# A change to a kernel

A Trainium2 kernel in raw Bass. Each change is traced through the code before it is run; then its result is given, and at the end why.

## The inputs

From the reference program:

~~~python
D_MODEL = 1024
BATCH = 1
SEQ = 256
DEPTH = 2
CHUNK = 64
Q_BLOCK = 128
HEAD_DIM = 64
D_MIX = D_MODEL
A_HEADS = 6
A_LEFT_CHUNKS = 8
A_REL_MAX = 128
A_NUM_REL = CHUNK + A_REL_MAX
B_HEADS = 5
IDX_HEADS = 8
IDX_DIM = 32
TOPK_MAX = 256
C_HEADS = 5
C_Q_RANK = 384
C_KV_RANK = 256
C_NOPE = 64
C_ROPE = 32
C_V = 64
D_FF = 2816
ROPE_THETA = 10000.0
EPS = 1e-6
NEG = -1e30
A_W = A_HEADS * HEAD_DIM
B_W = B_HEADS * HEAD_DIM
C_W = C_HEADS * C_V
IN_SIZES = (A_W, A_W, A_W, B_W, B_W, B_W, IDX_HEADS * IDX_DIM, IDX_DIM, IDX_HEADS,
            C_Q_RANK, C_KV_RANK, C_ROPE)
D_IN = 3 * A_W + 3 * B_W + IDX_HEADS * IDX_DIM + IDX_DIM + IDX_HEADS + C_Q_RANK + C_KV_RANK + C_ROPE
DEPTH_2 = 1
CTX_LEN = 256
GRID_W = 64
ML_WIDTH = D_MODEL // 2
ML_HEADS = 4
ML_HEAD_DIM = ML_WIDTH // ML_HEADS
ML_CHUNK = 128
GLA_WIDTH = D_MODEL - ML_WIDTH
GLA_HEADS = 4
GLA_DV = GLA_WIDTH // GLA_HEADS
GLA_KEY_WIDTH = GLA_WIDTH // 2
GLA_DK = GLA_KEY_WIDTH // GLA_HEADS
GLA_RANK = 16
def setup_inputs(seed=0):
    out = dict(first_inputs(seed))
    for name, value in second_inputs(seed + 1).items():
        if name != "x":
            out[name + "_2"] = value
    return out
def setup_inputs(seed=0):
    import zlib
    import numpy as np
    out = dict(_drawn_inputs(seed))
    spreads = {}
    factors = {'a_rel_bias': 3.405,
     'c_q_norm': 8.0,
     'c_kv_norm': 6.835,
     'ffn2_norm': 3.423,
     'b_mod_2': 2.813,
     'norm1_g_2': 7.836,
     'ml_norm_g_2': 64.0,
     'gla_alpha_b_2': 7.131,
     'gla_norm_g_2': 21.65,
     'norm2_g_2': 52.08,
     'norm_f_g_2': 8.463,
     'ml_conv_w_2': 6.406}
    for name, (base, spread) in spreads.items():
        noise = np.random.default_rng([zlib.crc32(name.encode()), seed]).standard_normal(out[name].shape)
        drawn = base * np.exp(spread * noise) if base else spread * noise
        out[name] = jnp.asarray(drawn.astype(out[name].dtype))
    for name, factor in factors.items():
        out[name] = (out[name] * factor).astype(out[name].dtype)
    return out
~~~

## The kernel

This version passes the check below. Parts that the changes do not touch are left out, as marked.

~~~python
import numpy as np
import concourse.bass as bass
from concourse import mybir
from contextlib import ExitStack
F32 = mybir.dt.float32
U32 = mybir.dt.uint32
F32R = mybir.dt.float32r
ALU = mybir.AluOpType
ACT = mybir.ActivationFunctionType
AX = mybir.AxisListType
NEG = -1e30
LOW = -3e38
EPS = 1e-6
class Queue:
    def __init__(self, sem, chained):
        self.sem, self.chained, self.n, self.items = sem, chained, 0, []
    def __call__(self, fn, *after, free=False):
# ... lines 18 to 20 left out
        self.items.append((after, fn, self.sem, 1))
        return (self.sem, self.n)
    def wait(self, *after):
        self.items.append((after, None, None, 0))
    def dma(self, fn, sem, *after):
        self.items.append((after, fn, sem, 16))
    def now(self):
        return (self.sem, self.n)
    def emit(self, engine):
        seen = {}
        for after, fn, sem, by in self.items:
# ... lines 32 to 37 left out
def build(nc, A, out, dbg, stop=None):
    ctx = ExitStack()
    with ctx:
# ... lines 41 to 44 left out
        PE = Queue(sem("s_pe"), False)
        V = Queue(sem("s_v"), True)
        S = Queue(sem("s_s"), True)
        G = Queue(sem("s_g"), True)
        SP = Queue(sem("s_sp"), False)
        outsem = sem("s_out")
        PB = [ctx.enter_context(nc.psum_tensor(f"PB{i}", [128, 512], F32)) for i in range(8)]
        def mm(o, l, r, st=True, sp=True):
            return lambda e: e.matmul(o, l, r, start=st, stop=sp)
        def P(ops, *after):
            def run(e):
                for f in ops:
                    x = f(e)
                return x
            return PE(run, *after)
        def barrier():
            now = [q.now() for q in (PE, V, S, G)]
            for q in (PE, V, S, G):
                q.wait(*[t for t in now if t[0] is not q.sem or q is not PE])
            return now
        NS, SLOT, BIGN = 5, 2240, 18460
        with (nc.sbuf_tensor("RAW", [128, NS * SLOT], F32) as RAW, nc.sbuf_tensor("HTF", [128, 8192], F32) as HTF,
              nc.sbuf_tensor("BIG", [128, BIGN], F32) as BIG, nc.sbuf_tensor("HIF", [128, NS * SLOT], F32) as HIF):
            pass
        LOWS = sb("LOWS", 128, NS * SLOT, dt=F32R)
        HTR = sb("HTR", 128, 8192, dt=F32R)
        BIGR = sb("BIGR", 128, BIGN, dt=F32R)
        HIGH = sb("HIGH", 128, NS * SLOT, dt=F32R)
        HTH = HTR[:, 0:4096].rearrange("p (k t) -> p k t", k=8)
        HTL = HTR[:, 4096:8192].rearrange("p (k t) -> p k t", k=8)
        X = sb("X", 128, 2, 1024)
        CST = sb("CST", 128, 768)
        IDENT, J, J8 = CST[:, 0:128], CST[:, 128:256], CST[:, 256:384]
        ROPE = CST[:, 384:768].rearrange("p (b n) -> p b n", b=2)
        COLS = sb("COLS", 128, 256)
        MODC = sb("MODC", 128, 64)
        CT = sb("CT", 128, 16)
        SM = sb("SM", 128, 256)
        ONES = sb("ONES", 128, 128)
        HALF = sb("HALF", 1, 128)
        NROW = sb("NROW", 1, 64)
        class Region:
            def __init__(self, base, at, end):
                self.base, self.at, self.end = base, at, end
            def __call__(self, *shape, parts=128):
                n = int(np.prod(shape))
                assert self.at + n <= self.end, (self.at, n, self.end)
                self.at += n
                return shaped(self.base[0:parts, self.at - n:self.at], shape)
        def shaped(v, shape):
            names = "abcd"[:len(shape)]
            if len(shape) > 1:
                v = v.rearrange("p (" + " ".join(names) + ") -> p " + " ".join(names),
                                **{k: s for k, s in zip(names[:-1], shape)})
            return v
        NX = NS + 2
        XAT = BIGN - 2 * SLOT * 2
        MEM = [(RAW, HIGH, LOWS, i * SLOT, i * SLOT) for i in range(NS)] + \
            [(BIG, BIGR, BIGR, XAT + i * SLOT, XAT + (2 + i) * SLOT) for i in range(2)]
        slot_sem = [sem(f"s_w{i}") for i in range(NX)]
        slot_n, last = [0] * NX, [None] * NX
# ... lines 106 to 113 stand in the diff
                self.sem, self.wide = slot_sem[i], wide
                self.size = int(np.prod(shape))
                assert self.size <= SLOT
                raw, high, low, a, c = MEM[i]
                self.raw, self.h, self.l = (shaped(m[:, x:x + self.size], shape)
                                            for m, x in ((raw, a), (high, c), (low, a)))
# ... lines 120 to 127 stand in the diff
                after = ()
                if t.before is not None:
                    if t.before.released is None:
                        return
                    after = t.before.released
                if t.i >= NS:
                    if t.wide not in extra:
# ... lines 135 to 140 left out
        def need(ahead=1):
            n = at["use"]
            at["use"] += 1
            while at["high"] < min(n + 2 + ahead, len(tiles)) and at["high"] < at["load"]:
                t = tiles[at["high"]]
                if t.split:
                    t.high = S((lambda t: lambda e: e.activation(t.h, t.raw, ACT.Copy))(t), t.arrived, free=True)
                at["high"] += 1
            while at["low"] < min(n + 1 + ahead, len(tiles)) and at["low"] < at["high"]:
                t = tiles[at["low"]]
                t.ready = t.arrived
                if t.split:
                    t.ready = V((lambda t: lambda e: e.tensor_tensor(t.l, t.raw, t.h.bitcast(F32), ALU.subtract))(t),
                                t.high, free=True)
                at["low"] += 1
            assert at["low"] > n, n
            return tiles[n]
# ... lines 158 to 164 left out
        def load_once(name, dst, src, *after):
            if name not in once:
                once[name] = [sem("s_" + name), 0]
            s = once[name]
            s[1] += 16
            SP.dma(lambda e: e.dma_start(dst, src), s[0], *after)
            return (s[0], s[1])
        def dump(name, view, *after):
            if name in dbg:
                SP.dma(lambda e: e.dma_start(dbg[name], view), outsem, *after)
                dumped[0] += 16
                for q in (PE, V, S, G):
                    q.wait((outsem, dumped[0]))
# ... lines 178 to 183 left out
        COL = {}
# ... lines 185 to 210 left out
        S.wait(cst, xin)
        ts = S(lambda e: e.activation(COLS[:, 192:208], COLS[:, 176:192], ACT.Silu), t)
        V(lambda e: e.tensor_copy(CT[:, :], COLS[:, 192:208]), ts)
        COND = CT[:, :].rearrange("p (w k) -> p w k", w=2)
        def col(name, i):
            c = COL[name] + i
            return COLS[:, c:c + 1]
        def rstd(views, n, dst, junk, *after):
            for i, v in enumerate(views):
                t = S((lambda v, i: lambda e: e.activation(junk[:, 0:n], v, ACT.Square,
                                                          accum_out=dst[:, i:i + 1]))(v, i), *after)
            k = len(views)
            V(lambda e: e.tensor_scalar(dst[:, 0:k], dst[:, 0:k], 1.0 / n, EPS, ALU.mult, ALU.add), t)
            t = V(lambda e: e.reciprocal(dst[:, 0:k], dst[:, 0:k]))
            t = S(lambda e: e.activation(dst[:, 0:k], dst[:, 0:k], ACT.Sqrt), t)
            return t
        def transposed(src, gain, toff=0, shift=None, banks=(4, 5, 6, 7), after=()):
            tok = None
            for j in range(4):
# ... lines 230 to 234 left out
                for k in range(2):
                    kc = 2 * j + k
                    hd, ld = HTH[:, kc, toff:toff + 256], HTL[:, kc, toff:toff + 256]
# ... lines 238 to 249 left out
                if shift is None:
                    for k in range(2):
                        kc = 2 * j + k
                        hd, ld = HTH[:, kc, toff:toff + 256], HTL[:, kc, toff:toff + 256]
# ... lines 254 to 258 left out
        def normed(hn, src, *after):
            t = rstd([src[:, b, :] for b in range(2)], 1024, SM[:, 0:2],
                     HTF[:, 0:1024] if hn is src else hn.rearrange("p b n -> p (b n)"), *after)
            for b in range(2):
                t = V((lambda b: lambda e: e.tensor_scalar(hn[:, b, :], src[:, b, :], SM[:, b:b + 1], None,
                                                          ALU.mult))(b), t)
            return t
# ... lines 266 to 271 stand in the diff
            wg = wg.rearrange("(k p) n -> p k n", p=128)
            wu = wu.rearrange("(k p) n -> p k n", p=128)
            wd = wd.rearrange("(f p) n -> p f n", p=128)
            wm = A["w_mod_2"][0].rearrange("(k p) n -> p k n", p=128)
            for j in range(11):
                phase = (l, which) if j > 1 else False
                plan(wg[:, :, j * 256:(j + 1) * 256], 8, 256, wide=phase)
# ... lines 279 to 283 left out
        def modulation(t, m, w, acc):
            a = acc[:, w, :]
            V(lambda e: e.tensor_scalar(a, t.raw[:, 0, :], COND[:, w, 0:1], None, ALU.mult), t.ready, PE.now())
            for k in range(1, 8):
                V((lambda k: lambda e: e.scalar_tensor_tensor(a, t.raw[:, k, :], COND[:, w, k:k + 1], a,
                                                             ALU.mult, ALU.add))(k))
            if w == (m < 8):
# ... lines 291 to 298 stand in the diff
            reg = Region(BIG, 0, BIGN)
            hn, sg, pr, acc = reg(2, 1024), reg(3, 256), reg(3, 256), reg(2, 256)
            ah = Region(BIGR, reg.at, BIGN)(3, 256)
            al = Region(BIGR, reg.at + 768, BIGN)(3, 256)
            name = f"ffn{which}_norm"
            assert reg.at + 1536 <= XAT
# ... lines 305 to 310 stand in the diff
            AH = 2
            pend = None
            def down(f):
                w = td[f // 2]
                c = f % 3
                ops = []
# ... lines 317 to 326 left out
            for f in range(22):
                c = f % 3
                if f % 2 == 0:
                    ws = [need(AH), need(AH)]
                bank = PB[4 + c]
                for s_ in range(2):
                    w = ws[s_]
                    q = slice((f % 2) * 128, (f % 2 + 1) * 128)
                    tk = P(mm3(bank[:, s_ * 256:(s_ + 1) * 256], [(w.h[:, k, q], w.l[:, k, q]) for k in range(8)],
                               [(HTH[:, k, 0:256], HTL[:, k, 0:256]) for k in range(8)]),
# ... lines 337 to 351 stand in the diff
                    if 3 <= j < 9:
                        tm, m = need(AH), MODS[l, which] + j - 3
                        pend = modulation(tm, m, 0, acc)
                    td[j] = need(AH)
                elif 3 <= f // 2 < 9 and m < 8:
                    pend = modulation(tm, m, 1, acc)
# ... lines 358 to 375 left out
        def transposes(jobs, banks, after):
            toks = []
            bank_free = {}
            for g in range(0, len(jobs), 4):
                bk = banks[(g // 4) % len(banks)]
                part = jobs[g:g + 4]
                ops = []
# ... lines 383 to 483 left out
        def hybrid(l):
# ... lines 485 to 500 left out
            now = barrier()
# ... lines 502 to 507 left out
            def latent_norms():
                V.wait(S.now())
# ... lines 510 to 518 left out
            def index_positions():
                V.wait(S.now(), PE.now())
# ... lines 521 to 629 left out
            beside = {3: [latent_norms], 4: [index_positions], 5: [latent_halves, index_columns],
                      7: [lambda: index_scores(1)],
                      8: [lambda: index_scores(0)],
                      9: [lambda: V.wait(S.now()), head_positions], 10: [rounds.pop(0) for _ in range(2)]}
# ... lines 634 to 669 left out
            S.wait(PE.now(), V.now())
            V.wait(PE.now())
# ... lines 672 to 691 left out
            for h in range(5):
                for b in range(2):
# ... lines 694 to 696 left out
                    units.append((BQ[r0:r0 + 64, h // 2, b * 128:(b + 1) * 128], BK[r0:r0 + 64, h // 2, 0:nk],
                                  [(0, nk, IDENT, SEL[:, b, 0:nk])],
                                  vs, O[:, b, 384 + h * 64:384 + (h + 1) * 64], 0.125, lambda: (tok["sel"],)))
            V.wait(*tt)
            S.wait(*tt)
            attend(units, pb, pt, rs, [lb, *tt], rounds)
            barrier()
# ... lines 704 to 713 stand in the diff
            prev = {}
            for j in range(4):
                w = need()
                for b in range(2):
                    bank = PB[4 + n % 4]
                    s = slice(b * 128, (b + 1) * 128)
                    tk = P(mm3(bank[:, 0:256], [(HTH[:, k, s], HTL[:, k, s]) for k in range(8)],
# ... lines 721 to 727 left out
                    prev[n] = V((lambda bank, xv: lambda e: e.tensor_tensor(xv, xv, bank[:, 0:256],
                                                                          ALU.add))(bank, xv), tk)
                    n += 1
                w.free(tk)
        def second():
            barrier()
            reg = Region(BIG, 0, BIGN)
            G1, G2 = reg(1024), reg(1024)
# ... lines 736 to 772 stand in the diff
            MO, GV, GR, GQ, GK = reg(2, 512), reg(4, 512), reg(2, 512), reg(2, 256), reg(2, 512)
            GLR = reg(512, parts=32)
            GT = SM[:, 0:64].rearrange("p (b g) -> p b g", b=4)
            barrier()
            V(lambda e: e.memset(VA[:, :, :, 128:129], 1.0))
            n = [0]
            prev = {}
            def project(prods, width, evac, arr, parts=128):
                m = n[0]
                bank = PB[m % 8]
# ... lines 783 to 788 left out
            def copy_to(dst, scale=1.0):
                def evac(q, src):
                    if q is V:
                        return lambda e: e.tensor_scalar(dst, src, scale, None, ALU.mult)
                    return lambda e: e.activation(dst, src, ACT.Copy, scale=scale)
                return evac
            def features(w, c0, m, nt, dst, scale=1.0):
                return project([((w.h[:, k, c0:c0 + m], w.l[:, k, c0:c0 + m]), (HTH[:, k, 0:nt], HTL[:, k, 0:nt]))
                                for k in range(8)], nt, copy_to(dst, scale),
                               w.ready, parts=m)
            def tokens(w, c0, m, b, dst):
                s = slice(b * 128, (b + 1) * 128)
                return project([((HTH[:, k, s], HTL[:, k, s]), (w.h[:, k, c0:c0 + m], w.l[:, k, c0:c0 + m]))
# ... lines 802 to 882 stand in the diff
            GP = tmp(4, 4, 8)
            V(lambda e: e.tensor_tensor(GT, GT, GB.unsqueeze(1).broadcast_to([128, 4, 16]), ALU.add), tb_)
# ... lines 885 to 889 left out
            barrier()
            ORD = [[2, 3, 0, 1], [3, 2, 1, 0]]
            ops = []
# ... lines 893 to 908 left out
            ts = S(lambda e: e.activation(lf, lf, ACT.Exp, scale=-1.0))
            V(lambda e: e.tensor_scalar(lf, lf, 1.0, None, ALU.add), ts)
            ts = S(lambda e: e.activation(lf, lf, ACT.Ln), V.now())
# ... lines 912 to 941 left out
            CP, NAT = tmp(4, 5, 8), tmp(4, 5, 8)
# ... lines 943 to 949 left out
            barrier()
            EE, ST, DGm = tmp(4, 128), tmp(4, 128), tmp(4, 128)
            CS = [tmp(4, 129), tmp(4, 129)]
            WVA = tmp(4, 129)
# ... lines 954 to 974 left out
            def outputs(d, c):
# ... lines 976 to 989 left out
                for p in range(2):
# ... lines 991 to 994 left out
                    ts = S((lambda p: lambda e: e.activation(PS1.rearrange("p h t -> p (h t)"),
# ... lines 996 to 1021 left out
                outputs(d, 3)
            dump("HM", HM.rearrange("p b h t -> p b (h t)"), V.now())
# ... lines 1024 to 1072 stand in the diff
            for d in range(2):
                end, mid = (63, 32) if d == 0 else (0, 31)
                for f in range(2):
                    bv = BB[:, d, f, :].rearrange("p (c t) -> p c t", t=64)
                    be = bv[:, :, end:end + 1]
# ... lines 1078 to 1093 left out
                for f in range(2):
                    tv = TF[:, f, :].rearrange("p (c h t) -> p c h t", c=2, h=2)
                    gv = GQ[:, f, :].rearrange("p (c h t) -> p c h t", c=2, h=2)
                    for x in range(2):
                        qv = QB[:, x, f, :].rearrange("p (c h t) -> p c h t", c=2, h=2)
                        V((lambda qv, tv, gv, x: lambda e: e.tensor_tensor(qv[:, :, x, :], tv[:, :, x, :],
                                                                         gv[:, :, x, :], ALU.mult))(qv, tv, gv, x))
                barrier()
# ... lines 1102 to 1145 stand in the diff
            dump("HG", HG, S.now())
            barrier()
            OO = keep.base[:, at_a:at_a + 2048].rearrange("p (b n) -> p b n", b=2)
            R8 = SM[:, 224:240]
            TT = BIG[:, at_a + 2048:at_a + 3072].rearrange("p (b n) -> p b n", b=2)
# ... lines 1151 to 1160 left out
            ts = S(lambda e: e.activation(R8, R8, ACT.Sqrt), V.now())
# ... lines 1162 to 1166 left out
            barrier()
# ... lines 1168 to 1170 left out
            barrier()
# ... lines 1172 to 1174 left out
        def peer(GA, G2, at_a):
# ... lines 1176 to 1187 left out
            V.wait(tkeys)
            S.wait(tkeys)
            PE.wait(tkeys)
# ... lines 1191 to 1205 left out
            GW, AV = reg(2, 8, 16), reg(2, 128)
            V.wait(tio, *tt)
# ... lines 1208 to 1301 left out
            NG = 20
# ... lines 1303 to 1307 left out
            ACC = HTF[:, 0:2048].rearrange("p (b n) -> p b n", b=2)
# ... lines 1309 to 1316 left out
            V.wait(*th2)
# ... lines 1318 to 1351 left out
            for g, (b, s_, j) in enumerate(order):
# ... lines 1353 to 1358 left out
                if s_ == 0:
# ... lines 1360 to 1363 left out
                    if j == 127:
                        while b not in tgw:
                            piece()
                        ts = S((lambda b: lambda e: e.activation(AV[:, b, :], AV[:, b, :], ACT.Gelu))(b), V.now())
# ... lines 1368 to 1370 left out
                elif j % 2:
                    d = diags[0]
                    diags[0] += 1
                    td = S((lambda d, b, j: lambda e: e.activation(DG[:, d % 4, :], IDENT, ACT.Copy,
                                                                  scale=AV[:, b, j:j + 1]))(d, b, j),
# ... lines 1376 to 1388 left out
        def finish():
            if stop:
                t = barrier()
                SP.dma(lambda e: e.dma_start(out.rearrange("o (b p) n -> p (o b) n", p=128), X[:, :, :]), outsem, *t)
                dumped[0] += 16
            SP.wait((outsem, dumped[0]))
# ... lines 1395 to 1403 stand in the diff
        def program():
            for l in range(2):
                plan_ffn(l, 1)
                plan_hybrid(l)
                plan_ffn(l, 2)
# ... lines 1409 to 1474 left out
    arrays, A = {}, {}
# ... lines 1476 to 1491 left out
    arrays, A = tensors(nc, inputs)
# ... lines 1493 to 1496 left out
~~~

## The check

Each version is built for the chip and then run in the instruction-level simulator with its race detector on. The run must end, and the outputs must be finite and agree with the reference within bounds. A version can fail by a data race, a semaphore race, a deadlock, NaN or inf, wrong values, a read of memory that it has not written, or a refusal by the build. The simulator fills memory that was never written with NaN and refuses most reads of bytes that still belong to an earlier tile.

## Change 1, to the kernel above

~~~diff
--- before.py
+++ after.py
@@ -106,8 +106,8 @@
         tiles, extra = [], {}
         at = {"load": 0, "high": 0, "low": 0, "use": 0}
         class Tile:
-            def __init__(self, n, src, shape, split, wide):
-                some = range(NX if wide else NS)
+            def __init__(self, n, src, shape, split, wide, slots):
+                some = range(NX if wide else slots)
                 i = min(some, key=lambda i: -1 if last[i] is None else last[i].n)
                 self.n, self.i, self.src, self.split, self.released = n, i, src, split, None
                 self.before, last[i] = last[i], self
@@ -120,8 +120,8 @@
             def free(self, *tokens):
                 self.released = tokens
                 loads()
-        def plan(src, *shape, split=True, wide=False):
-            tiles.append(Tile(len(tiles), src, shape, split, wide))
+        def plan(src, *shape, split=True, wide=False, slots=NS):
+            tiles.append(Tile(len(tiles), src, shape, split, wide, slots))
         def loads():
             while at["load"] < len(tiles):
                 t = tiles[at["load"]]
@@ -266,6 +266,7 @@
         def halves(src, dst_h, dst_l, *after):
             V(lambda e: e.tensor_copy(dst_h, src), *after)
             return V(lambda e: e.tensor_tensor(dst_l, src, dst_h.bitcast(F32), ALU.subtract))
+        GA = SM[:, 160:208].rearrange("p (s k) -> p s k", s=6)
         MODS = {(0, 1): 0, (0, 2): 6, (1, 1): 12, (1, 2): 18}
         def plan_ffn(l, which):
             wg, wu, wd = (A[f"ffn{which}_w_{x}"][l] for x in ("gate", "up", "down"))
@@ -291,8 +292,8 @@
                 t.free(V.now())
             return [mm(PB[7][:, 2 * w + h:2 * w + h + 1], a[:, h * 128:(h + 1) * 128], ONES[:, 0:1])
                     for h in range(2)], V.now(), m, w
-        def modulation_out(ops, tv, m, w):
-            tk = P(ops, tv)
+        def modulation_out(ops, tv, m, w, *after):
+            tk = P(ops, tv, *after)
             V(lambda e: e.tensor_tensor(MODC[:, 48 * w + 2 * m:48 * w + 2 * m + 2], PB[7][:, 2 * w:2 * w + 2],
                                         COLS[:, 128 + 2 * m:130 + 2 * m], ALU.add), tk)
         def ffn(l, which):
@@ -305,6 +306,12 @@
             now = barrier()
             extra[l, which] = tuple(now)
             loads()
+            context = (l, which) == (1, 2)
+            if context:
+                cx = Region(BIG, reg.at + 1536, XAT)
+                CX, junk = cx(2, 1024), cx(1024)
+                c2 = load_once("c2", CX, A["ctx_2"].rearrange("o (b p) n -> p (o b) n", p=128), *now)
+                gn = COLS[:, COL["norm1_g_2"]:COL["norm1_g_2"] + 8]
             t = normed(hn, X, V.now())
             ready = transposed(hn, lambda kc: col(name, l * 8 + kc), after=(t,))
             ta, tdown, td = {}, {}, {}
@@ -337,15 +344,37 @@
                            ready, w.ready, *([tg[f - 3]] if f >= 3 else []))
                     if f % 2:
                         w.free(tk)
+                kc = f - 5
+                if context and 0 <= kc < 8:
+                    tc = P([(lambda kc, b: lambda e: e.transpose(
+                        PB[7][:, 256 + b * 128:384 + b * 128], CX[:, b, kc * 128:(kc + 1) * 128], IDENT))(kc, b)
+                        for b in range(2)], tcx, V.now())
                 ts = S((lambda c, bank: lambda e: e.activation(sg[:, c, :], bank[:, 0:256], ACT.Silu))(c, bank),
                        tk, *([ta[f - 3]] if f >= 3 else []), free=True)
                 tg[f] = V((lambda c, bank: lambda e: e.tensor_tensor(pr[:, c, :], bank[:, 256:512], sg[:, c, :],
                                                                     ALU.mult))(c, bank), ts)
                 ta[f] = halves(pr[:, c, :], ah[:, c, :], al[:, c, :], *([tdown[f - 3]] if f >= 3 else []))
+                if context and 0 <= kc < 8:
+                    hd, y = (m[:, kc * 512 + 256:kc * 512 + 512] for m in (HTR, HTF[:, 4096:8192]))
+                    ld = HTR[:, 4096 + kc * 512 + 256:4096 + kc * 512 + 512]
+                    tcx = V((lambda y, kc: lambda e: e.tensor_scalar(
+                        y, PB[7][:, 256:512], GA[:, 2, kc:kc + 1], GA[:, 3, kc:kc + 1], ALU.mult,
+                        ALU.add))(y, kc), tc)
+                    V((lambda hd, y: lambda e: e.tensor_copy(hd, y))(hd, y))
+                    V((lambda ld, hd, y: lambda e: e.tensor_tensor(ld, y, hd.bitcast(F32), ALU.subtract))(ld, hd, y))
+                if context and f == 3:
+                    V(lambda e: e.scalar_tensor_tensor(GA[:, 2, :], MODC[:, 56:64], 1.0, gn, ALU.add, ALU.mult))
+                    V(lambda e: e.tensor_copy(GA[:, 3, :], MODC[:, 48:56]))
+                    tcx = rstd([CX[:, b, :] for b in range(2)], 1024, SM[:, 2:4], junk, c2)
+                    V.wait(c2)
+                if context and f == 4:
+                    for b in range(2):
+                        tcx = V((lambda b: lambda e: e.tensor_scalar(CX[:, b, :], CX[:, b, :], SM[:, 2 + b:3 + b],
+                                                                    None, ALU.mult))(b), tcx)
                 if f >= 1:
                     down(f - 1)
                 if pend is not None:
-                    modulation_out(*pend)
+                    modulation_out(*pend, *([tcx] if context and kc >= 0 else []))
                     pend = None
                 if f % 2 == 0:
                     j = f // 2
@@ -704,10 +733,10 @@
             dump(f"O{l}", O, V.now())
             project_out(O, None)
             dump(f"X{l}", X[:, :, :], V.now())
-        def plan_out(w):
+        def plan_out(w, slots=NS):
             wv = w.rearrange("(k p) n -> p k n", p=128)
             for j in range(4):
-                plan(wv[:, :, j * 256:(j + 1) * 256], 8, 256)
+                plan(wv[:, :, j * 256:(j + 1) * 256], 8, 256, slots=slots)
         def project_out(O, gate, gains=None):
             ready = transposed(O, gains, banks=(0, 1, 2, 3))
             n = 0
@@ -736,37 +765,22 @@
             at_a = reg.at
             hn = reg(2, 1024)
             reg.at = at_a + 3072
-            CX = Region(BIG, reg.at, BIGN)(2, 1024)
-            FG = Region(BIG, reg.at + 2048, BIGN)(1024)
+            FG = Region(BIG, reg.at, BIGN)(1024)
             now = V.now(), S.now(), PE.now(), G.now()
-            c2 = load_once("c2", FG, A["final_norm"].partition_broadcast(128), *now)
-            c2 = load_once("c2", CX, A["ctx_2"].rearrange("o (b p) n -> p (o b) n", p=128), *now)
-            GA = SM[:, 160:208].rearrange("p (s k) -> p s k", s=6)
-            for s, (sc, sh, name) in enumerate(((8, 0, "norm1_g_2"), (56, 48, "norm1_g_2"), (32, 24, "norm2_g_2"))):
+            fg = load_once("fg", FG, A["final_norm"].partition_broadcast(128), *now)
+            for s, (sc, sh, name) in ((0, (8, 0, "norm1_g_2")), (2, (32, 24, "norm2_g_2"))):
                 gn = COLS[:, COL[name]:COL[name] + 8]
                 V((lambda s, sc, gn: lambda e: e.scalar_tensor_tensor(
                     GA[:, 2 * s, :], MODC[:, sc:sc + 8], 1.0, gn, ALU.add, ALU.mult))(s, sc, gn))
                 V((lambda s, sh: lambda e: e.tensor_copy(GA[:, 2 * s + 1, :], MODC[:, sh:sh + 8]))(s, sh))
-            V.wait(c2)
-            S.wait(c2)
-            t = normed(CX, CX, V.now())
-            transposed(CX, lambda kc: GA[:, 2, kc:kc + 1], toff=256, shift=lambda kc: GA[:, 3, kc:kc + 1], after=(t,))
             tr = rstd([X[:, b, :] for b in range(2)], 1024, SM[:, 0:2], hn.rearrange("p b n -> p (b n)"), V.now())
             for b in range(2):
                 V((lambda b: lambda e: e.scalar_tensor_tensor(X[:, b, :], X[:, b, :], SM[:, b:b + 1], FG,
-                                                             ALU.mult, ALU.mult))(b), tr)
+                                                             ALU.mult, ALU.mult))(b), tr, fg)
             dump("XN", X[:, :, :], V.now())
             t = normed(hn, X, V.now())
             ready = transposed(hn, lambda kc: GA[:, 0, kc:kc + 1], shift=lambda kc: GA[:, 1, kc:kc + 1],
                                banks=(0, 1, 2, 3), after=(t,))
-            for g_, c0 in ((G1, 16), (G2, 40)):
-                dg = hn.rearrange("p b n -> p (b n)")[:, 0:1024]
-                td_ = V((lambda c0, dg: lambda e: e.tensor_tensor(
-                    dg.rearrange("p (k t) -> p k t", t=128), IDENT.unsqueeze(1).broadcast_to([128, 8, 128]),
-                    MODC[:, c0:c0 + 8].unsqueeze(2).broadcast_to([128, 8, 128]), ALU.mult))(c0, dg), PE.now())
-                for h in range(2):
-                    tk = P([mm(PB[h][:, :], ONES[:, :], dg[:, h * 512:(h + 1) * 512])], td_)
-                    V((lambda g_, h: lambda e: e.tensor_copy(g_[:, h * 512:(h + 1) * 512], PB[h][:, :]))(g_, h), tk)
             QR, KR = Region(BIG, at_a, at_a + 3072)(4, 256), Region(BIG, at_a + 1024, at_a + 3072)(4, 512)
             QT, KT, KTOK = reg(4, 256), reg(4, 512), reg(4, 512)
             VA = reg(4, 4, 129)
@@ -802,81 +816,167 @@
                                 for k in range(8)], m,
                                copy_to(dst) if len(dst.shape) == 2 else
                                (lambda q, src: copy_to(dst)(q, src.rearrange("p (h d) -> p h d", d=128))), w.ready)
+            def spare(ops, evac, q, *after):
+                m = n[0]
+                n[0] += 1
+                bank = PB[m % 8]
+                tk = P(ops(bank), *after, *([prev[m - 8]] if m >= 8 else []))
+                prev[m] = q(evac(bank), tk, free=True)
+            dg = RAW[:, 4 * SLOT:4 * SLOT + 1024]
+            def residual_gate(g_, c0):
+                t = PE.now()
+                for k in range(8):
+                    t = S((lambda k: lambda e: e.activation(dg[:, k * 128:(k + 1) * 128], IDENT, ACT.Copy,
+                                                           scale=MODC[:, c0 + k:c0 + k + 1]))(k), t, free=True)
+                for h in range(2):
+                    spare(lambda bank: [mm(bank[:, :], ONES[:, :], dg[:, h * 512:(h + 1) * 512])],
+                          lambda bank: (lambda bank, h: lambda e: e.activation(
+                              g_[:, h * 512:(h + 1) * 512], bank[:, :], ACT.Copy))(bank, h), S, S.now())
+            cw = COL["ml_conv_w_2"]
+            def convolved(x, h):
+                src, dst, h0, nt = ((QR, QT, 0, 256), (KR, KT, 4, 512))[x]
+                w0, w1, w2 = (COLS[:, cw + 8 * j + h0 + h:cw + 8 * j + h0 + h + 1] for j in range(3))
+                u, y = src[:, h, :], dst[:, h, :]
+                V.wait(S.now())
+                V((lambda u, y, w1: lambda e: e.tensor_scalar(y, u, w1, None, ALU.mult))(u, y, w1))
+                parts = [(u[:, 0:256].rearrange("p (r t) -> p r t", t=64),
+                          y[:, 0:256].rearrange("p (r t) -> p r t", t=64), 64)]
+                if nt == 512:
+                    parts.append((u[:, 256:512].rearrange("p (r t) -> p r t", t=256),
+                                  y[:, 256:512].rearrange("p (r t) -> p r t", t=256), 256))
+                for uu, yy, m in parts:
+                    for wc, a_, b_ in ((w0, slice(1, m), slice(0, m - 1)), (w2, slice(0, m - 1), slice(1, m))):
+                        V((lambda uu, yy, wc, a_, b_: lambda e: e.scalar_tensor_tensor(
+                            yy[:, :, a_], uu[:, :, b_], wc, yy[:, :, a_], ALU.mult, ALU.add))(uu, yy, wc, a_, b_))
+                ts = S((lambda y: lambda e: e.activation(y, y, ACT.Silu))(y), V.now())
+                return ts, y
+            scaled = []
+            def scale_keys():
+                while scaled:
+                    ts, y = scaled.pop(0)
+                    V((lambda y: lambda e: e.tensor_scalar(y, y, float(128 ** -0.5), None, ALU.mult))(y), ts)
+            def keys_by_token():
+                for b in range(4):
+                    spare(lambda bank: [(lambda h: lambda e: e.transpose(
+                        bank[:, h * 128:(h + 1) * 128], KT[:, h, b * 128:(b + 1) * 128], IDENT))(h) for h in range(4)],
+                        lambda bank: (lambda bank, b: (lambda e: e.activation(KTOK[:, b, :], bank[:, :], ACT.Copy))
+                                      if b % 2 else (lambda e: e.tensor_copy(KTOK[:, b, :], bank[:, :])))(bank, b),
+                        (V, S)[b % 2], V.now())
+            D64, W2 = Region(BIG, at_a, at_a + 512)(512), Region(BIG, at_a + 512, at_a + 1024)(512, parts=32)
+            LA = shaped(HIF[:, 4 * SLOT:4 * SLOT + 2048], (2, 2, 512))
+            BB = shaped(RAW[:, 4 * SLOT:4 * SLOT + 2048], (2, 2, 512))
+            tw = []
+            def gate_weights_in():
+                tz = V(lambda e: e.memset(W2, 0.0))
+                tw.append(load_once("d64", D64, A["c_cst2"][:, 1536:2048], tz))
+                for d in range(2):
+                    tw.append(load_once("lrw", W2[d * 16:(d + 1) * 16, d * 256:(d + 1) * 256],
+                                        A["gla_lr_w2_2"][0, d], tz))
+            def gate_inputs():
+                V.wait(S.now(), PE.now())
+                for d in range(2):
+                    for f in range(2):
+                        spare(lambda bank: [mm(bank[:, :], W2[:, d * 256 + f * 128:d * 256 + (f + 1) * 128], GLR)],
+                              lambda bank: (lambda bank, d, f: lambda e: e.tensor_scalar(
+                                  LA[:, d, f, :], bank[:, :], col("gla_alpha_b_2", 2 * d + f), None,
+                                  ALU.add))(bank, d, f), V, V.now(), S.now(), *tw)
+                S.wait(PE.now())
+                S(lambda e: e.activation(BB, LA, ACT.Abs), V.now())
+                gate_inputs.t = S(lambda e: e.activation(BB, BB, ACT.Exp, scale=-1.0))
+            def gate_logs():
+                V(lambda e: e.tensor_scalar(BB, BB, 1.0, None, ALU.add), gate_inputs.t)
+                gate_logs.t = S(lambda e: e.activation(BB, BB, ACT.Ln), V.now())
+                V(lambda e: e.tensor_scalar(LA, LA, 0.0, None, ALU.min))
+            def gate_values():
+                V(lambda e: e.tensor_tensor(LA, LA, BB, ALU.subtract), gate_logs.t)
+                V(lambda e: e.tensor_scalar(LA, LA, 1.0 / 16, None, ALU.mult))
+            def gate_sums():
+                t = V.now()
+                V.wait(*tw)
+                for d in range(2):
+                    for f in range(2):
+                        V((lambda d, f: lambda e: e.tensor_tensor_scan(BB[:, d, f, :], D64, LA[:, d, f, :], 0.0,
+                                                                      ALU.mult, ALU.add))(d, f), t, free=True)
+            def gate_reversed():
+                for f in range(2):
+                    bv = BB[:, 1, f, :].rearrange("p (c t) -> p c t", t=64)
+                    lv = LA[:, 1, f, :].rearrange("p (c t) -> p c t", t=64)
+                    V((lambda bv, lv: lambda e: e.tensor_tensor(lv, lv, bv, ALU.subtract))(bv, lv))
+                    V((lambda bv, lv: lambda e: e.tensor_tensor(
+                        lv, lv, bv[:, :, 63:64].broadcast_to([128, 8, 64]), ALU.add))(bv, lv))
+                    V((lambda f: lambda e: e.tensor_copy(BB[:, 1, f, :], LA[:, 1, f, :]))(f))
             for j in range(2):
                 w = need()
                 for k in range(2):
                     tk = features(w, k * 128, 128, 256, QR[:, 2 * j + k, :])
                 w.free(tk)
+            residual_gate(G1, 16)
             for j in range(2):
                 w = need()
                 for k in range(2):
                     tk = features(w, k * 128, 128, 512, KR[:, 2 * j + k, :])
                 w.free(tk)
+                convolved(0, 2 * j)
+                convolved(0, 2 * j + 1)
+            gate_weights_in()
+            residual_gate(G2, 40)
+            w = need()
+            for b in range(2):
+                tokens(w, 0, 232, b, GR[:, b, 280:512])
+            tk = features(w, 232, 32, 512, GLR)
+            w.free(tk)
+            scaled.append(convolved(1, 0))
+            w = need()
+            for b in range(4):
+                tokens(w, 0, 16, b, GT[:, b, :])
+            gate_inputs()
+            for k in range(2):
+                tk = features(w, 16 + k * 128, 128, 256, GQ[:, k, :], 0.125)
+            w.free(tk)
+            scaled.append(convolved(1, 1))
+            w = need()
+            for k in range(2):
+                tk = features(w, k * 128, 128, 512, GK[:, k, :])
+            w.free(tk)
+            gate_logs()
+            scaled.append(convolved(1, 2))
             for j in range(2):
                 w = need()
                 for b in range(4):
                     tk = tokens(w, 0, 256, b, VA[:, b, 2 * j:2 * j + 2, 0:128])
                 w.free(tk)
+                if j == 0:
+                    gate_values()
+                    scaled.append(convolved(1, 3))
+                else:
+                    gate_sums()
             for j in range(2):
                 w = need()
                 for b in range(2):
                     tk = tokens(w, 0, 256, b, MO[:, b, j * 256:(j + 1) * 256])
                 w.free(tk)
-            w = need()
-            for b in range(4):
-                tokens(w, 0, 16, b, GT[:, b, :])
-            for k in range(2):
-                tk = features(w, 16 + k * 128, 128, 256, GQ[:, k, :], 0.125)
-            w.free(tk)
-            w = need()
-            for k in range(2):
-                tk = features(w, k * 128, 128, 512, GK[:, k, :])
-            w.free(tk)
+                (gate_reversed, scale_keys)[j]()
             for j in range(2):
                 w = need()
                 for b in range(4):
                     tk = tokens(w, 0, 256, b, GV[:, b, j * 256:(j + 1) * 256])
                 w.free(tk)
+                if j == 0:
+                    keys_by_token()
             w = need()
             for b in range(2):
                 tk = tokens(w, 0, 280, b, GR[:, b, 0:280])
-            w.free(tk)
-            w = need()
-            for b in range(2):
-                tokens(w, 0, 232, b, GR[:, b, 280:512])
-            tk = features(w, 232, 32, 512, GLR)
             w.free(tk)
             t = barrier()
             C2 = HTF[:, 6128:8192]
             c2 = load_once("c2", C2, A["c_cst2"], *t)
             MASK = C2[:, 0:256].rearrange("p (d t) -> p d t", d=2)
             GM = C2[:, 256:512].rearrange("p (d t) -> p d t", d=2)
-            D0, D1, D64 = C2[0:8, 512:1024], C2[0:8, 1024:1536], C2[:, 1536:2048]
+            D0, D1 = C2[0:8, 512:1024], C2[0:8, 1024:1536]
             V.wait(c2)
             PE.wait(c2)
-            cw = COL["ml_conv_w_2"]
-            for src, dst, h0, nt in ((QR, QT, 0, 256), (KR, KT, 4, 512)):
-                for h in range(4):
-                    w0, w1, w2 = (COLS[:, cw + 8 * j + h0 + h:cw + 8 * j + h0 + h + 1] for j in range(3))
-                    u, y = src[:, h, :], dst[:, h, :]
-                    V((lambda u, y, w1: lambda e: e.tensor_scalar(y, u, w1, None, ALU.mult))(u, y, w1))
-                    parts = [(u[:, 0:256].rearrange("p (r t) -> p r t", t=64),
-                              y[:, 0:256].rearrange("p (r t) -> p r t", t=64), 64)]
-                    if nt == 512:
-                        parts.append((u[:, 256:512].rearrange("p (r t) -> p r t", t=256),
-                                      y[:, 256:512].rearrange("p (r t) -> p r t", t=256), 256))
-                    for uu, yy, m in parts:
-                        for wc, a_, b_ in ((w0, slice(1, m), slice(0, m - 1)), (w2, slice(0, m - 1), slice(1, m))):
-                            V((lambda uu, yy, wc, a_, b_: lambda e: e.scalar_tensor_tensor(
-                                yy[:, :, a_], uu[:, :, b_], wc, yy[:, :, a_], ALU.mult, ALU.add))(uu, yy, wc, a_, b_))
-            ts = S(lambda e: e.activation(QT, QT, ACT.Silu), V.now())
-            ts = S(lambda e: e.activation(KT, KT, ACT.Silu))
-            V(lambda e: e.tensor_scalar(KT, KT, float(128 ** -0.5), None, ALU.mult), ts)
+            ts = S(lambda e: e.activation(GR, GR, ACT.Silu))
             ts = S(lambda e: e.activation(MO, MO, ACT.Sigmoid))
-            ts = S(lambda e: e.activation(GR, GR, ACT.Silu))
-            barrier()
-            transposes([(KTOK[:, b, h * 128:(h + 1) * 128], KT[:, h, b * 128:(b + 1) * 128])
-                        for b in range(4) for h in range(4)], list(range(8)), (V.now(),))
             tmp = Region(HTF, 0, 6128)
             GB = tmp(16)
             tb_ = load_once("gb", GB, A["ml_gate_b_2"][0].partition_broadcast(128), *t)
@@ -1024,49 +1124,19 @@
             t = barrier()
             ht2 = Region(HTF, 0, 6128)
             keep = Region(BIG, at_a, at_a + 3072 + 7184)
-            LA, BB = keep(2, 2, 512), keep(2, 2, 512)
-            W2 = keep(512, parts=32)
             QB = keep(2, 2, 256)
             QQ, KK, KST = keep(2, 256), keep(2, 256), keep(4, 256)
             SS = [keep(2, 256), keep(2, 256)]
-            AT = keep(4, 128)
+            AT = [keep(4, 128), keep(4, 128)]
             HMc = keep(2, 512)
             HG, TE, TF = ht2(2, 512), ht2(2, 512), ht2(2, 256)
             KS, EBE = ht2(2, 512), ht2(2, 2, 8)
             V(lambda e: e.tensor_copy(HMc, HM.rearrange("p b h t -> p b (h t)")))
             V.wait(*barrier())
-            tz = V(lambda e: e.memset(W2, 0.0))
-            for d in range(2):
-                tw = load_once("lrw", W2[d * 16:(d + 1) * 16, d * 256:(d + 1) * 256], A["gla_lr_w2_2"][0, d], tz, *t)
             V(lambda e: e.memset(SS[0], 0.0))
             V(lambda e: e.memset(SS[1], 0.0))
             V(lambda e: e.memset(QB, 0.0))
-            ops = [mm(PB[2 * d + f][:, :], W2[:, d * 256 + f * 128:d * 256 + (f + 1) * 128], GLR)
-                   for d in range(2) for f in range(2)]
-            tk = P(ops, tw, V.now())
-            for d in range(2):
-                for f in range(2):
-                    V((lambda d, f: lambda e: e.tensor_scalar(LA[:, d, f, :], PB[2 * d + f][:, :],
-                                                             col("gla_alpha_b_2", 2 * d + f), None, ALU.add))(d, f), tk)
-            S(lambda e: e.activation(BB, LA, ACT.Abs), V.now())
-            ts = S(lambda e: e.activation(BB, BB, ACT.Exp, scale=-1.0))
-            V(lambda e: e.tensor_scalar(BB, BB, 1.0, None, ALU.add), ts)
-            ts = S(lambda e: e.activation(BB, BB, ACT.Ln), V.now())
-            V(lambda e: e.tensor_scalar(LA, LA, 0.0, None, ALU.min))
-            V(lambda e: e.tensor_tensor(LA, LA, BB, ALU.subtract), ts)
-            V(lambda e: e.tensor_scalar(LA, LA, 1.0 / 16, None, ALU.mult))
-            for d in range(2):
-                for f in range(2):
-                    V((lambda d, f: lambda e: e.tensor_tensor_scan(BB[:, d, f, :], D64, LA[:, d, f, :], 0.0,
-                                                                  ALU.mult, ALU.add))(d, f))
-            for f in range(2):
-                bv = BB[:, 1, f, :].rearrange("p (c t) -> p c t", t=64)
-                lv = LA[:, 1, f, :].rearrange("p (c t) -> p c t", t=64)
-                V((lambda bv, lv: lambda e: e.tensor_tensor(lv, lv, bv, ALU.subtract))(bv, lv))
-                V((lambda bv, lv: lambda e: e.tensor_tensor(
-                    lv, lv, bv[:, :, 63:64].broadcast_to([128, 8, 64]), ALU.add))(bv, lv))
-                V((lambda f: lambda e: e.tensor_copy(BB[:, 1, f, :], LA[:, 1, f, :]))(f))
-            ZR = AT[0:1, :, :].rearrange("p h t -> p (h t)")
+            ZR = AT[0][0:1, :, :].rearrange("p h t -> p (h t)")
             V(lambda e: e.memset(ZR, 0.0))
             P([mm(PB[6 + b][:, :], ONES[0:1, :], ZR, True, False) for b in range(2)], V.now())
             pair = [0]
@@ -1102,44 +1172,63 @@
                 transposes([(KST[:, b, f * 128:(f + 1) * 128], KS[:, f, b * 128:(b + 1) * 128])
                             for b in range(4) for f in range(2)], [0, 1], (V.now(),))
                 barrier()
+                t0 = V.now()
+                gm = GM[:, d, :].unsqueeze(1).broadcast_to([128, 2, 128])
+                tk, ta = {}, {}
                 for b in range(2):
                     s = slice(b * 128, (b + 1) * 128)
-                    gm = GM[:, d, :].unsqueeze(1).broadcast_to([128, 2, 128])
                     for x in range(2):
                         r = slice(64 * x, 64 * x + 64)
-                        bank = PB[(2, 5)[x]]
-                        tk = P([mm(bank[:, f * 128:(f + 1) * 128], KK[r, f, s], QQ[r, f, s]) for f in range(2)],
-                               V.now())
-                        av = AT.rearrange("p (f x) t -> p f x t", x=2)[:, :, x, :]
-                        pv2 = bank[:, 0:256].rearrange("p (h t) -> p h t", h=2)
-                        V((lambda av, pv2, gm: lambda e: e.tensor_tensor(av, pv2, gm, ALU.min))(av, pv2, gm), tk)
-                        V((lambda av, gm: lambda e: e.scalar_tensor_tensor(av, gm, -1.0, av, ALU.mult,
-                                                                         ALU.max))(av, gm))
-                    P([mm(PB[6 + b][:, h * 128:(h + 1) * 128], AT[:, h, :], GV[:, b, h * 128:(h + 1) * 128],
+                        bank = PB[(2, 5, 0, 1)[2 * b + x]]
+                        tk[b, x] = P([mm(bank[:, f * 128:(f + 1) * 128], KK[r, f, s], QQ[r, f, s])
+                                      for f in range(2)], t0)
+                for b in range(2):
+                    for step in range(2):
+                        for x in range(2):
+                            av = AT[b].rearrange("p (f x) t -> p f x t", x=2)[:, :, x, :]
+                            pv2 = PB[(2, 5, 0, 1)[2 * b + x]][:, 0:256].rearrange("p (h t) -> p h t", h=2)
+                            if step == 0:
+                                ta[x] = V((lambda av, pv2, gm: lambda e: e.tensor_tensor(av, pv2, gm, ALU.min))(
+                                    av, pv2, gm), tk[b, x], free=True)
+                            else:
+                                V((lambda av, gm: lambda e: e.scalar_tensor_tensor(
+                                    av, gm, -1.0, av, ALU.mult, ALU.max))(av, gm), ta[x], free=True)
+                    P([mm(PB[6 + b][:, h * 128:(h + 1) * 128], AT[b][:, h, :], GV[:, b, h * 128:(h + 1) * 128],
                           False, False) for h in range(4)], V.now())
-                    V.wait(PE.now())
                 chunks = [4, 5, 6, 7, 0, 1, 2, 3] if d == 0 else [7, 6, 5, 4, 3, 2, 1, 0]
                 if d == 1:
                     V(lambda e: e.memset(SS[0], 0.0), PE.now())
+                tadd, tss, tread = {}, {-1: V.now()}, {}
+                def add(n_):
+                    b, x = chunks[n_] // 2, chunks[n_] % 2
+                    tadd[n_] = P([mm(PB[3 + n_ % 2][:, f * 256:(f + 1) * 256],
+                                     KST[64 * x:64 * x + 64, b, f * 128:(f + 1) * 128],
+                                     GV[64 * x:64 * x + 64, b, f * 256:(f + 1) * 256]) for f in range(2)],
+                                 t0, *([tss[n_ - 2]] if n_ > 1 else []))
+                add(0)
+                add(1)
                 for n_, ch in enumerate(chunks):
                     b, x = ch // 2, ch % 2
                     cur, nxt = SS[n_ % 2], SS[(n_ + 1) % 2]
-                    if n_ >= 4:
-                        last = d == 1 and n_ == 7
-                        P([mm(PB[6 + b][:, f * 256:(f + 1) * 256], QB[:, x, f, b * 128:(b + 1) * 128], cur[:, f, :],
-                              False, (d == 1 and x == 0 and f == 1)) for f in range(2)], V.now())
+                    bank = PB[3 + n_ % 2]
                     if n_ < 7:
-                        bank = PB[3 + n_ % 2]
-                        tk = P([mm(bank[:, f * 256:(f + 1) * 256], KST[64 * x:64 * x + 64, b, f * 128:(f + 1) * 128],
-                                   GV[64 * x:64 * x + 64, b, f * 256:(f + 1) * 256]) for f in range(2)], V.now())
                         for f in range(2):
                             for h in range(2):
                                 r = slice(64 * h, 64 * h + 64)
                                 q = slice(128 * h, 128 * h + 128)
-                                V((lambda cur, nxt, f, r, q, bank, h, ch, d: lambda e: e.scalar_tensor_tensor(
-                                    nxt[r, f, q], cur[r, f, q], EBE[r, d, f, ch:ch + 1],
-                                    bank[r, f * 256 + 128 * h:f * 256 + 128 * h + 128], ALU.mult, ALU.add))(
-                                        cur, nxt, f, r, q, bank, h, ch, d), tk)
+                                tss[n_] = V((lambda cur, nxt, f, r, q, bank, h, ch, d: lambda e:
+                                             e.scalar_tensor_tensor(
+                                                 nxt[r, f, q], cur[r, f, q], EBE[r, d, f, ch:ch + 1],
+                                                 bank[r, f * 256 + 128 * h:f * 256 + 128 * h + 128], ALU.mult,
+                                                 ALU.add))(cur, nxt, f, r, q, bank, h, ch, d),
+                                            tadd[n_], tss[n_ - 1], *([tread[n_ - 1]] if n_ - 1 in tread else []),
+                                            free=True)
+                    if n_ >= 4:
+                        tread[n_] = P([mm(PB[6 + b][:, f * 256:(f + 1) * 256], QB[:, x, f, b * 128:(b + 1) * 128],
+                                          cur[:, f, :], False, (d == 1 and x == 0 and f == 1)) for f in range(2)],
+                                      tss[n_ - 1])
+                    if n_ + 2 < 7:
+                        add(n_ + 2)
                 barrier()
             for b in range(2):
                 S((lambda b: lambda e: e.activation(HG[:, b, :], PB[6 + b][:, :], ACT.Copy))(b))
@@ -1395,9 +1484,9 @@
         def plan_second():
             wv = A["w_in_2"][0].rearrange("(k p) n -> p k n", p=128)
             cuts = [256 * i for i in range(9)] + [2320, 2576, 2832, 3088, 3368, 3632]
-            for a_, b_ in zip(cuts, cuts[1:]):
-                plan(wv[:, :, a_:b_], 8, b_ - a_)
-            plan_out(A["w_out_2"][0])
+            for i in (0, 1, 2, 3, 13, 8, 9, 4, 5, 6, 7, 10, 11, 12):
+                plan(wv[:, :, cuts[i]:cuts[i + 1]], 8, cuts[i + 1] - cuts[i], slots=NS - 1)
+            plan_out(A["w_out_2"][0], NS - 1)
             wq = A["peer_wq_2"][0].rearrange("(k p) n -> p k n", p=128)
             for j in range(8):
                 plan(wq[:, :, j * 256:(j + 1) * 256], 8, 256)
~~~

### Trace

1. The hunks in order.
   - `Tile`/`plan`: a `slots` argument limits which weight slots a tile may take.
   - `GA` moves up to `SM[:, 160:208]`.
   - `modulation_out` takes extra tokens for its PE write of PB[7].
   - `ffn(1, 2)`: `CX` and `junk` in BIG, DMA semaphore `c2`, transposes in PB[7] columns 256:512, writes of HTR/HTF token columns 256:512.
   - `plan_out`: passes `slots` on.
   - `second`, head: the context block and gate broadcasts leave; `FG` gets semaphore `fg`.
   - `second`, projections: `dg` and `BB` in RAW slot 4, `LA` in HIF slot 4, `D64`/`W2` over QR, semaphores `d64` and `lrw`; new order of `need()`.
   - GLA: two `AT` buffers, scores in PB[2], PB[5], PB[0], PB[1], state sums in PB[3]/PB[4].
   - `plan_second`: reordered tiles, `slots=NS - 1` for the projection and output tiles, default for `wq`.

2. Space in `ffn`: `hn`, `sg`, `pr`, `acc` take 2048 + 768 + 768 + 512 = 4096 columns, and `ah`/`al` take 1536, to 5632. `CX` (2048) and `junk` (1024) end at 8704. XAT = 18460 - 8960 = 9500. It fits, and the extra slots start above it.

3. Context writes in `ffn`. For kc = 0, `hd` is `HTR[:, 256:512]`, which is HTH[:, 0, 256:512]; `ld` is 4096 higher, and `y` lies on the same bytes as `ld`. The last is kc = 7 at f = 12. Of HTH and HTL the FFN matmuls read only columns 0:256, so those columns do not meet. V writes y, then hd, then ld in a chained queue.

4. First trips: at f = 3, `GA[:, 2, :]` and `GA[:, 3, :]` are written from `MODC[:, 48:64]`. These are m = 0..7 with w = 1, made by the earlier FFNs, since `MODS` is 0 and 6 for layer 0. `tcx` starts from `rstd(..., c2)`, and at f = 4 V scales CX. At f = 5 PE transposes after `tcx, V.now()`. Could `tcx` be unbound in `modulation_out`? The guard `kc >= 0` means f >= 5, after f = 3. Closed.

5. PB[7]: does a modulation write collide with V's read of columns 256:512? PE waits `tcx`, the V read of this trip, before the modulation matmul, and the next transpose waits `V.now()`, which includes V's evacuation of columns 0:4. The Trainium skill's PSUM page says same bank and quadrant accesses by two engines collide; both directions are ordered. Nothing accumulates there across the two uses, so clearing of written-bits is harmless.

6. `D64` occupies at_a..at_a+512 and `W2` at_a+512..at_a+1024, exactly QR. `convolved(0, 0..3)` is queued before `gate_weights_in()`; the memset of W2 is later on chained V, and all three DMAs wait `tz`. QR is finished by then.

7. `lrw`: `tw` now keeps both tokens, (lrw, 16) and (lrw, 32), while both DMAs may be in flight. The removed code kept only the last token. Can a wait for 16 be met by a mix of the two? By the DMA page of the Trainium skill, shared semaphores do fill that way. The wait for 32 is in the same list, so the data is ordered. Whether 16 is emitted as a wait of its own depends on `emit`, whose body is left out. This stays a possible semaphore race, not established.

8. Slot 4 as scratch. `dg`, then `BB`, uses `RAW[:, 4 * SLOT:4 * SLOT + 2048]`, bytes of MEM[4]'s raw and low views. Number the tiles of `second` from 0: projections 0..13 and output tiles 14..17 all have `slots=4`, so they cycle through slots 0..3. Tile 14 follows tile 10, tile 17 follows tile 13.

9. What comes next? `plan(wq[:, :, j * 256:(j + 1) * 256], 8, 256)` has no `slots`, so `some = range(5)`. The choice is the slot with the smallest `last[i].n`. Slots 0..3 end with tiles 14..17; slot 4 last held an earlier tile, from before `second`. Therefore wq tile 18 takes slot 4, with `before` set to that old tile.

10. When is tile 18 loaded? `loads()` runs in tile order and, for a tile in slots 0 to 4, returns only if `t.before.released is None`. Tile 13 is the last projection tile (cuts index 12), and its use ends with `tk = tokens(w, 0, 280, b, GR[:, b, 0:280])` and `w.free(tk)`. That call lets tile 17 through. Next is tile 18, whose predecessor in slot 4 was released back in the FFN, and `t.i >= NS` is false for 4. Its DMA is put on SP right there, with `after` equal to that old release. Lines 135 to 140 are left out; nothing printed records that slot 4 is borrowed.

11. Does this DMA touch live bytes? Its size is 8 * 256 = 2048 columns at RAW 4 * SLOT, the whole of `BB`. `gate_sums` and `gate_reversed` have filled BB by then. After the projections, GLA still reads it: `bv = BB[:, d, f, :].rearrange("p (c t) -> p c t", t=64)` and `be = bv[:, :, end:end + 1]`, for d = 0 and d = 1. No printed reader waits on slot 4's semaphore, and the DMA waits on none of those readers.

12. Could SP's order save it? SP waits on tile 13's release before tile 17, so tile 18 is issued after the last projection matmul. That is before the later mLSTM and GLA, so it makes the overwrite certain to be issued early. `c2` is issued behind it on SP. In time the write most likely lands long before GLA, giving query weights in place of BB.

13. `LA` is in HIF slot 4. Its other writer would be the ScalarE high cast of tile 18. `need()` in `project_out` at tile 16 reaches `n + 2 + ahead` = 19, hence casts tile 18, but only after the barriers that end GLA. LA is not hit; BB is.

14. GLA changes: `add(n_)` for n_ > 1 waits `tss[n_ - 2]`, the last V read of that bank; `nxt` at step n_ waits `tread[n_ - 1]`, the reader of the buffer it overwrites. At n_ = 5, `tread[4]` exists and covers SS[0]. The second `step` of AT waits `ta[x]`, and the PE products wait `V.now()`. PB[2], PB[5], PB[0], PB[1] are distinct. These close.

15. Weighing: the `lrw` wait is possible but hangs on unseen `emit`. The prefetch of the first `wq` tile into slot 4 follows from the printed planner and `loads()`: a DMA write of RAW slot 4 that waits on none of V's later reads of BB. The race detector should report a data race; without it the values would be wrong.

Verdict before the run: it fails with a data race (chance of passing: 9 in 100).

### Result

The version failed with a semaphore race.

~~~text
SemaphoreRace: PE (I-8793) waits for semaphore $119 s_lrw >= 16, which can be met by SP (I-474) (incremented it to 16) and also by SP (I-475) (incremented it to 32): on hardware the wait may pass after either.
~~~

## Trying a fix

Step 7 found it: PE (I-8793) waits `s_lrw` >= 16, kept in `tw`, while SP's I-474 and I-475 are unordered. Only 32 should be awaited. Also mended: the slot 4 prefetch of steps 10 and 11, and `keys_by_token`, whose deferred transposes read an unbound `b`.

~~~diff
--- before.py
+++ after.py
@@ -858,6 +858,6 @@
             def keys_by_token():
                 for b in range(4):
-                    spare(lambda bank: [(lambda h: lambda e: e.transpose(
-                        bank[:, h * 128:(h + 1) * 128], KT[:, h, b * 128:(b + 1) * 128], IDENT))(h) for h in range(4)],
+                    spare(lambda bank: [(lambda h, b: lambda e: e.transpose(
+                        bank[:, h * 128:(h + 1) * 128], KT[:, h, b * 128:(b + 1) * 128], IDENT))(h, b) for h in range(4)],
                         lambda bank: (lambda bank, b: (lambda e: e.activation(KTOK[:, b, :], bank[:, :], ACT.Copy))
                                       if b % 2 else (lambda e: e.tensor_copy(KTOK[:, b, :], bank[:, :])))(bank, b),
@@ -871,6 +871,7 @@
                 tw.append(load_once("d64", D64, A["c_cst2"][:, 1536:2048], tz))
                 for d in range(2):
-                    tw.append(load_once("lrw", W2[d * 16:(d + 1) * 16, d * 256:(d + 1) * 256],
-                                        A["gla_lr_w2_2"][0, d], tz))
+                    t = load_once("lrw", W2[d * 16:(d + 1) * 16, d * 256:(d + 1) * 256],
+                                  A["gla_lr_w2_2"][0, d], tz)
+                tw.append(t)
             def gate_inputs():
                 V.wait(S.now(), PE.now())
@@ -1490,5 +1491,5 @@
             wq = A["peer_wq_2"][0].rearrange("(k p) n -> p k n", p=128)
             for j in range(8):
-                plan(wq[:, :, j * 256:(j + 1) * 256], 8, 256)
+                plan(wq[:, :, j * 256:(j + 1) * 256], 8, 256, slots=NS if j else NS - 1)
         def program():
             for l in range(2):
~~~

Of `lrw`, `tw` now holds only 32, the sum of both DMAs. The first `wq` tile follows tile 14 in its slot, so SP waits for a matmul of `project_out`, after the GLA barriers; the next tile then takes slot 4 behind that wait, and BB survives. Bound `b` gives each KTOK block its own keys instead of block 3's. No SBUF is added. The shifted slots in `peer` and unprinted readers remain the risk. Chance of passing: 77 in 100.

The patched version passed the check.

The run confirms the three mends together; none was run alone, nor was the patched version run on a chip. The `lrw` edit cures the ambiguous threshold by keeping only the wait for 32, without adding order. The `wq` edit gives up the early prefetch of the first `wq` tile; the next takes slot 4 behind it, and waited behind the release of tile 14 before the edit too. That the transposes are deferred past the loop likely holds, but it rests on `emit`, whose body is left out.

## Why change 1 failed

Two DMAs in flight on one semaphore fill its count jointly, as the DMA page of the Trainium skill says, so only their total names a state in which both blocks have landed. The removed code, `tw = load_once(...)` in a loop, kept only the last token and so waited for that total.

On a chip the wait for 16 alone would prove nothing. The same token list also carries 32 ahead of the matmul, so if `emit` issues both waits, no stale W2 is read and only the checker objects. The body of `emit` is left out, and no chip run was made.

The trace in hindsight. Step 7 named the rule on shared semaphores, then set it aside: "This stays a possible semaphore race". It left open whether `emit` issues the wait for 16, and step 15 ranked it below the slot 4 overwrite, so that its verdict, a data race, named the wrong failure. The list keeping both tokens and the removed `tw = load_once(...)` pointed to the fault; that the wait for 16 is issued is shown by the message. PE also meets that wait in `gate_inputs`, well before tile 18's DMA is issued.

Steps 8 to 11 hold by the printed planner: tile 18 takes slot 4 while `BB` is live. The patched version lacks this fault: `slots=NS if j else NS - 1` sends that tile to the slot of tile 14, and the next tile is issued on SP behind its wait. The overwrite's outcome in the failing version was not run.

No step visited `keys_by_token`. Its inner `lambda e` captures `b` late, so if `emit` calls it after the loop every transpose reads block 3 of KT: wrong values, not run. The patched version binds `b`.

To carry over. When a change starts collecting DMA tokens in a list, check whether two of them come from one semaphore with both DMAs in flight. An intermediate threshold among the waits is then ambiguous even if the final total is waited for too.
